# A change to a kernel

A Trainium2 kernel in raw Bass. Each change is traced through the code before it is run; then its result is given, and at the end why.

## The inputs

From the reference program:

~~~python
D_MODEL = 2048
BATCH = 1
SEQ = 256
DEPTH = 2
MEM_LEN = 256
HEAD_DIM = 128
RET_HEADS = 4
RET_WIDTH = RET_HEADS * HEAD_DIM
RET_CHUNK = 128
MLA_HEADS = 4
MLA_NOPE = 128
MLA_ROPE = 64
MLA_V = 128
MLA_Q_RANK = 384
MLA_KV_RANK = 128
MLA_WIDTH = MLA_HEADS * MLA_V
ATTN_BLOCK = 128
MLSTM_HEADS = 4
MLSTM_WIDTH = MLSTM_HEADS * HEAD_DIM
MLSTM_CHUNK = 128
CONV_WIDTH = 4
MEM_HEADS = 4
MEM_WIDTH = MEM_HEADS * HEAD_DIM
MIX_WIDTH = RET_WIDTH + MLA_WIDTH + MLSTM_WIDTH + MEM_WIDTH
ROPE_THETA = 10000.0
LN_EPS = 1e-5
RMS_EPS = 1e-6
DEEPNORM_ALPHA = (2 * DEPTH) ** 0.25
DEEPNORM_BETA = (8 * DEPTH) ** -0.25
IN_SPLITS = (RET_WIDTH, RET_WIDTH, RET_WIDTH,
             MLA_Q_RANK, MLA_KV_RANK, MLA_ROPE,
             MLSTM_WIDTH, MLSTM_WIDTH, MLSTM_WIDTH,
             MLSTM_HEADS, MLSTM_HEADS,
             MEM_WIDTH,
             MIX_WIDTH)
IN_WIDTH = sum(IN_SPLITS)
kernel_name = "hymba_ret_mla_mlstm_deepnorm"
_drawn_inputs = setup_inputs
def setup_inputs(seed: int = 0) -> dict:
    key = jax.random.key(seed)
    ks = jax.random.split(key, 24)
    f32 = jnp.float32
    def nrm(k, shape, std):
        return jax.random.normal(k, shape, f32) * std
    def gain(k, shape):
        return 1.0 + 0.02 * jax.random.normal(k, shape, f32)
    L = DEPTH
    return {
        "x": nrm(ks[0], (BATCH, SEQ, D_MODEL), 1.0),
        "mem": nrm(ks[1], (BATCH, MEM_LEN, D_MODEL), 1.0),
        "positions": jnp.tile(jnp.arange(SEQ, dtype=jnp.int32)[None, :], (BATCH, 1)),
        "w_in": nrm(ks[2], (L, D_MODEL, IN_WIDTH), D_MODEL ** -0.5),
        "ret_norm_g": gain(ks[3], (L, RET_WIDTH)),
        "mla_q_norm_g": gain(ks[4], (L, MLA_Q_RANK)),
        "mla_w_uq": nrm(ks[5], (L, MLA_Q_RANK, MLA_HEADS * (MLA_NOPE + MLA_ROPE)), MLA_Q_RANK ** -0.5),
        "mla_kv_norm_g": gain(ks[6], (L, MLA_KV_RANK)),
        "mla_w_ukv": nrm(ks[7], (L, MLA_KV_RANK, MLA_HEADS * (MLA_NOPE + MLA_V)), MLA_KV_RANK ** -0.5),
        "ml_conv_w": nrm(ks[8], (L, CONV_WIDTH, MLSTM_WIDTH), CONV_WIDTH ** -0.5),
        "ml_conv_b": nrm(ks[9], (L, MLSTM_WIDTH), 0.02),
        "ml_w_q": nrm(ks[10], (L, MLSTM_HEADS, HEAD_DIM, HEAD_DIM), HEAD_DIM ** -0.5),
        "ml_w_k": nrm(ks[11], (L, MLSTM_HEADS, HEAD_DIM, HEAD_DIM), HEAD_DIM ** -0.5),
        "ml_i_bias": nrm(ks[12], (L, MLSTM_HEADS), 0.1),
        "ml_f_bias": jnp.linspace(3.0, 6.0, MLSTM_HEADS, dtype=f32)[None, :] + nrm(ks[13], (L, MLSTM_HEADS), 0.1),
        "ml_skip": gain(ks[14], (L, MLSTM_WIDTH)),
        "ml_norm_g": gain(ks[15], (L, MLSTM_WIDTH)),
        "w_mem_kv": nrm(ks[16], (L, D_MODEL, 2 * MEM_WIDTH), D_MODEL ** -0.5),
        "w_out": nrm(ks[17], (L, MIX_WIDTH, D_MODEL), DEEPNORM_BETA * MIX_WIDTH ** -0.5),
        "ln_g": gain(ks[18], (L, D_MODEL)),
        "ln_b": nrm(ks[19], (L, D_MODEL), 0.02),
    }
def setup_inputs(seed=0):
    import zlib
    import numpy as np
    out = dict(_drawn_inputs(seed))
    spreads = {}
    factors = {'mem': 3.695,
     'ret_norm_g': 8.0,
     'mla_q_norm_g': 8.0,
     'mla_kv_norm_g': 8.0,
     'ml_conv_b': 8.0,
     'ml_i_bias': 64.0,
     'ml_skip': 23.343,
     'ml_norm_g': 8.0,
     'w_mem_kv': 3.553}
    for name, (base, spread) in spreads.items():
        noise = np.random.default_rng([zlib.crc32(name.encode()), seed]).standard_normal(out[name].shape)
        drawn = base * np.exp(spread * noise) if base else spread * noise
        out[name] = __import__('jax').numpy.asarray(drawn.astype(out[name].dtype))
    for name, factor in factors.items():
        out[name] = (out[name] * factor).astype(out[name].dtype)
    return out
~~~

## The kernel

This version passes the check below. Parts that the changes do not touch are left out, as marked.

~~~python
from contextlib import ExitStack
import numpy as np
import concourse.bass as bass
from concourse import mybir
F32 = mybir.dt.float32
F32R = mybir.dt.float32r
I32 = mybir.dt.int32
ALU = mybir.AluOpType
ACT = mybir.ActivationFunctionType
AX = mybir.AxisListType
P = 128
DEPTH = 2
D_MODEL = 2048
SEQ = 256
MEM_LEN = 256
HEADS = 4
HD = 128
NOPE, ROT = 128, 64
QRANK, KVRANK = 384, 128
TAPS = 4
NT = SEQ // P
KT = D_MODEL // P
GROUPS = 4
W = HEADS * HD
# ... lines 25 to 33 left out
_names = ("rq", "rk", "rv", "aq", "akv", "ape", "lx", "lv", "lo", "li", "lf", "cq", "z")
COL = dict(zip(_names, np.concatenate([[0], np.cumsum(_sizes)[:-1]]).tolist()))
AKV_W = 256
SMALL = AKV_W - KVRANK
C_GATE, C_CQ = ROT, ROT + 2 * HEADS
QHEAD = SMALL - C_CQ
# ... lines 40 to 48 stand in the diff
CI = {c[0]: i for i, c in enumerate(CHUNKS)}
OUT0 = CI["out0"]
# ... lines 51 to 53 left out
SPAN = [KT // 2 if layout == "feat" else KT for _, _, layout in CHUNKS]
# ... lines 55 to 64 left out
RING = 5
# ... lines 66 to 74 left out
FR, FM = HD // 2, ROT // 2
# ... lines 76 to 78 left out
def _put(table, slot, *step):
    table.setdefault(slot, []).append(step)
for _j in range(8):
# ... lines 82 to 100 left out
for _j in range(8):
# ... lines 102 to 104 left out
    if _j:
        _put(FIRST_ACT, 2 * _j - 1, "m_hi", _j + 1)
_put(FIRST_ACT, 0, "m_hi", 1)
_put(FIRST_ACT, 44, "rotary", 0)
for _h in range(HEADS):
    _put(ACT_AT, (76, 80, 86, 92)[_h], "mem_exp", _h)
# ... lines 111 to 133 stand in the diff
    _put(LATER_DVE, 21 + 2 * _j, "x_lo", _j)
    _put(FIRST_DVE, 16 + 2 * _j, "x_lo", _j)
# ... lines 136 to 142 stand in the diff
    _put(DVE_AT, (76, 80, 86, 92)[_h], "mem_max", _h)
    _put(DVE_AT, (78, 82, 88, 94)[_h], "mem_norm", _h)
    _put(DVE_AT, 85 + 6 * _h + _h // 2, "lo", "mem_pT", _h)
    _put(DVE_AT, 158 + 6 * _h, "mla_max", _h)
    _put(DVE_AT, 162 + 6 * _h, "mla_norm", _h)
# ... lines 148 to 160 stand in the diff
        (111, "ml_gap", 0), (112, "ml_gap", 1), (119, "ml_gap", 2), (120, "ml_gap", 3),
        (115, "ml_weigh", 0), (117, "ml_weigh", 1), (124, "ml_weigh", 2), (126, "ml_weigh", 3), (126, "skip", 0),
        (127, "ml_out", 0), (128, "ml_out", 1), (132, "ml_out", 2), (134, "ml_out", 3),
        (136, "cell_gate", 0), (137, "cell_gate", 1), (139, "cell_stats", 0), (140, "cell_stats", 1),
        (142, "cell_norm", 0), (144, "cell_norm", 1), (145, "turn", "cell"),
        (137, "q_rope", 0), (138, "q_rope", 1), (139, "turn_rotary", 0),
        (162, "cellT", 0), (168, "cellT", 1),
        (148, "rope_rq", 0), (150, "rope_rq", 1), (152, "turn", "rq"),
# ... lines 169 to 184 stand in the diff
    _put(LATER_ACT, _t, "kept_hi", _n)
    _put(LATER_DVE, _t + 1, "kept_lo", _n)
for _k in range(3):
    _put(ACT_AT, 48 + _k, "wuq", _k)
    _put(DVE_AT, 49 + _k, "lo", "wuq", _k)
_put(ACT_AT, 121, "cqT", 0)
# ... lines 191 to 220 left out
    def __init__(self, sem, per_layer, before=0, step=1):
        self.sem, self.per_layer, self.before, self.step = sem, per_layer, before, step
    def at(self, layer, i):
        return layer * (self.per_layer * self.step) + (self.before + i + 1) * self.step
def build_trunk(nc, a, out):
    ctx = ExitStack()
    with ctx:
        def sb(name, shape, dt=F32):
            return ctx.enter_context(nc.sbuf_tensor(name, shape, dt))
        def signal(name, per_layer, before=0, step=1):
            return Signal(ctx.enter_context(nc.semaphore(name)), per_layer, before, step)
# ... lines 232 to 244 left out
        Y = sb("Y", [P, KT * SEQ])
        raw = sb("raw", [P, RAW, 2 * 512])
        hi, lo = sb("hi", [P, RING, 512], F32R), sb("lo", [P, RING, 512], F32R)
# ... lines 248 to 258 left out
        B, Br = zip(*(row_of[i] for i in range(10)))
# ... lines 260 to 285 left out
        heads = lambda buf: buf[:, 0:1024].rearrange("p (h t) -> p h t", h=HEADS)
# ... lines 287 to 295 left out
        cell = B[5][:, 0:1024].rearrange("p (i w) -> p i w", i=NT)
# ... lines 297 to 313 left out
        yT = Y[:, :].rearrange("p (k t) -> p k t", k=KT)
        junk = tmp
        turn_from = {"c": B[7][:, 0:1024], "cell": B[5][:, 0:1024], "rq": Y[:, 1024:2048], "rk": Y[:, 2048:3072],
                     "ret": Y[:, 0:1024]}
        squares = {"c": B[8][:, 0:1024], "cell": B[6][:, 0:1024], "rq": Y[:, 0:1024], "rk": Y[:, 3072:4096],
                   "ret": B[7][:, 0:1024]}
        turn_to = {"c": B[7][:, 0:1024], "cell": B[5][:, 0:1024], "rq": B[0][:, 0:1024], "rk": B[8][:, 0:1024],
                   "ret": B[8][:, 0:1024]}
        squares["rot"], turn_to["rot"] = B[3][:, 0:6 * P], B[8][:, 0:6 * P]
# ... lines 323 to 328 stand in the diff
            return turn_to[name].rearrange("p (a i j r) -> p j i a r", a=4, i=NT, j=4)[:, j]
        early = [Br[i][:, :].rearrange("p (a k t) -> p a k t", a=2, k=2) for i in (1, 2, 3, 0)]
        def y_part(part, j):
            if j < len(early):
                return early[j][:, part, :, :]
            return (xh, xl)[part][:, OUT_ORDER[2 * j]:OUT_ORDER[2 * j] + 2, :]
# ... lines 335 to 337 left out
        acc = ctx.enter_context(nc.psum_tensor("acc", [P, 2, 2, 512], F32))
        work = ctx.enter_context(nc.psum_tensor("work", [P, NBANK, 512], F32))
        raw_full = [signal(f"raw_full{s}", PAIRS // RAW, step=16) for s in range(RAW)]
        hi_done = signal("hi_done", SLOTS)
# ... lines 342 to 348 stand in the diff
        bank_read = [signal(f"bank_read{b}", 0, before=1) for b in range(NBANK)]
        memb_in = [signal(f"mem_in{q}", 0, step=16) for q in range(len(MEM_PIECES))]
# ... lines 351 to 358 left out
        angles, tables = signal("angles", 0), signal("tables", 0)
# ... lines 360 to 365 left out
        x_hi, x_lo = signal("x_hi", 8), signal("x_lo", 8)
        y_hi, y_lo = signal("y_hi", 8), signal("y_lo", 8)
# ... lines 368 to 384 left out
        ret_var, ret_pow = signal("ret_var", 2), signal("ret_pow", 2)
        ln_var, ln_mean, ln_pow = signal("ln_var", 1), signal("ln_mean", 1), signal("ln_pow", 1)
# ... lines 387 to 393 stand in the diff
        c_scaled, keys_turned = signal("c_scaled", 2), signal("keys_turned", 2)
        alone = signal("alone", 0)
# ... lines 396 to 401 left out
        def wait_turned(eng, l, name):
            eng.wait_ge(turn_in[name].sem, turn_in[name].at(l, 0))
        def stand_alone(eng):
            eng.sem_inc(alone.sem, 1)
# ... lines 406 to 420 left out
        def wait_read(eng, l, *jobs):
            last = {}
            for job in jobs:
                b, u = bank_of(l, job)
                last[b] = max(u, last.get(b, 0))
            for b, u in last.items():
                eng.wait_ge(bank_read[b].sem, bank_read[b].at(0, u))
        def free_bank(l, *job):
            return bank_read[bank_of(l, job)[0]].sem
        def wait_chunk(eng, l, c):
            eng.wait_ge(tile_used.sem, tile_used.at(l, SLOT_AT[c + 1] - 1))
        def acc_turn(l, c):
            return divmod(l * LAST + c, 2)
        def wait_acc_free(eng, l, c):
            n, p = acc_turn(l, c)
            eng.wait_ge(acc_read[p].sem, acc_read[p].at(0, 2 * n - 1))
        def wait_acc_read(eng, l, c, halves=2):
            n, p = acc_turn(l, c)
            eng.wait_ge(acc_read[p].sem, acc_read[p].at(0, 2 * n + halves - 1))
        def acc_sem(l, name):
# ... lines 441 to 456 stand in the diff
                    place[:, 2304:3072].rearrange("p (k t) -> p k t", k=3))
        uq_low = (Yr[:, 1024:3328].rearrange("p (k h e) -> p k h e", k=3, h=HEADS),
                  Br[8][:, 0:768].rearrange("p (k t) -> p k t", k=3))
        def operand(l, name, i):
# ... lines 461 to 467 left out
            if name == "ckvT":
# ... lines 469 to 475 stand in the diff
        block = ctx.enter_context(nc.Block())
        def load_x(eng, cb):
            eng.dma_start(X[:, :, cb * 512:(cb + 1) * 512],
                          a["x"][:, cb * 512:(cb + 1) * 512].rearrange("(i p) n -> p i n", p=P))\
                .then_inc(x_in[cb].sem, 16)
# ... lines 481 to 488 left out
        def _(sp):
            for l in range(DEPTH):
                for m in range(PAIRS):
# ... lines 492 to 494 left out
                    src = a["w"][l:l + 1, at:at + 2 * P * w].rearrange("o (p n) -> p (o n)", p=P)
                    if l == 0 and m == 0:
                        sp.dma_start(raw[:, 0, 0:w], src[:, 0:w]).then_inc(raw_head.sem, 16)
                        sp.dma_start(raw[:, 0, w:2 * w], src[:, w:2 * w]).then_inc(raw_full[0].sem, 16)
                    else:
                        sp.dma_start(raw[:, m % RAW, 0:2 * w], src).then_inc(raw_full[m % RAW].sem, 16)
# ... lines 501 to 505 left out
                    if l == 0 and m in (5, 6, 7, 8):
                        q = m - 5
                        sp.dma_start(Y[:, q * 1024:(q + 1) * 1024], a["x_t"][:, q * 1024:(q + 1) * 1024])\
# ... lines 509 to 511 left out
                        sp.dma_start(freq[:, :], a["freq"]).then_inc(rotary_in.sem, 16)
                    if l == 0 and m == 14:
# ... lines 514 to 522 stand in the diff
                    if m == 22:
                        if l == 0:
                            sp.wait_ge(x_lo.sem, x_lo.at(0, 7))
                        else:
                            sp.wait_ge(y_lo.sem, y_lo.at(l - 1, 7))
                        sp.dma_start(Y[:, 0:1024], a["wukv"][l:l + 1, :].rearrange("o (p n) -> p (o n)", p=P))\
# ... lines 529 to 536 stand in the diff
                        sp.wait_ge(scan_done.sem, scan_done.at(l, 0))
                        sp.dma_start(a["mrow"], row[1]).then_inc(mrow_out.sem, 16)
# ... lines 539 to 543 left out
                    if m in TURN_OUT_AT:
                        name = TURN_OUT_AT[m]
                        sp.wait_ge(squared[name].sem, squared[name].at(l, squared[name].per_layer - 1))
                        sp.dma_start(a["turn"][TURNS.index(name), :, 0:TURN_COLS[name]], squares[name]).then_inc(turn_out[name].sem, 16)
# ... lines 548 to 553 stand in the diff
                            wait_job(sp, l, ("mla_qn", 1))
                        n = TURN_COLS[name] // 4
                        for b in range(4):
                            sp.dma_start(turn_to[name][b * 32:(b + 1) * 32, :].rearrange("c (a n) -> c a n", a=4),
                                         a["turn"][TURNS.index(name), :, b * n:(b + 1) * n]
                                         .rearrange("(a c) n -> c a n", a=4)).then_inc(turn_in[name].sem, 16)
                    if l == DEPTH - 1 and m in (130, 132, 134, 136):
                        q = (m - 130) // 2
                        sp.wait_ge(gated.sem, gated.at(l, 7))
# ... lines 563 to 566 left out
                    if l == DEPTH - 1 and m == 140:
                        sp.wait_ge(y_lo.sem, y_lo.at(l, 7))
# ... lines 569 to 587 left out
        def _(pool):
# ... lines 589 to 611 left out
        def _(act):
# ... lines 613 to 621 left out
            def m_hi(n):
                k, part = mem_part(n)
                q = max(q for q, (first, _) in enumerate(MEM_PIECES) if first <= k.start)
                act.wait_ge(memb_in[q].sem, 16)
                act.activation(mh[:, k, :], part, ACT.Copy).then_inc(mem_hi.sem, 1)
            m_hi(0)
            for l in range(DEPTH):
# ... lines 629 to 635 left out
                def rotary(_):
# ... lines 637 to 639 left out
                    act.activation(sin[:, 1, :, :], angle[:, 0, :, :], ACT.Sin).then_inc(tables.sem, 1)
# ... lines 641 to 652 left out
                def y_hi_(j):
# ... lines 654 to 658 left out
                    act.wait_ge(gated.sem, gated.at(l, j))
                    act.activation(y_part(0, j), yT[:, k:k + 2, :], ACT.Copy).then_inc(y_hi.sem, 1)
# ... lines 661 to 666 left out
                def hi_of(name):
                    def go(i):
# ... lines 669 to 673 left out
                        elif name == "wuq":
                            act.wait_ge(mlaw_in.sem, mlaw_in.at(l, 1))
# ... lines 676 to 693 stand in the diff
                       .then_inc(lo_part.sem, 1)
                def mem_exp(h):
# ... lines 696 to 709 left out
                def silu_conv(q):
# ... lines 711 to 714 left out
                def akv(i):
                    wait_chunk(act, l, CI["akv"])
# ... lines 717 to 724 left out
                def aq(i):
                    wait_chunk(act, l, CI["aq"])
# ... lines 727 to 740 left out
                def ml_fold(_):
                    wait_job(act, l, ("ml_fold", 0))
                    act.wait_ge(conv_done.sem, conv_done.at(l, 0))
                    act.activation(qk[:, :, :], bank(l, ("ml_fold", 0)).rearrange("p (h d) -> p h d", h=HEADS), ACT.Copy)\
                       .then_inc(free_bank(l, "ml_fold", 0), 1)
# ... lines 746 to 755 left out
                def lv(i):
                    wait_chunk(act, l, CI["lv"])
                    act.wait_ge(ones_done.sem, ones_done.at(l, 0))
                    act.activation(lv1[:, i, :, 0:HD], A(l, "lv", i).rearrange("p (h e) -> p h e", h=HEADS), ACT.Copy)\
                       .then_inc(acc_sem(l, "lv"), 1)
                def lo_(i):
                    wait_chunk(act, l, CI["lo"])
                    act.activation(sigo[:, i, :], A(l, "lo", i), ACT.Sigmoid).then_inc(acc_sem(l, "lo"), 1)
                def rv_(i):
                    wait_chunk(act, l, CI["rv"])
                    if i == 0:
                        act.wait_ge(turn_out["cell"].sem, turn_out["cell"].at(l, 0))
                    act.activation(rv[:, i, :], A(l, "rv", i), ACT.Copy).then_inc(acc_sem(l, "rv"), 1)
                def kpeT(_):
                    wait_turned(act, l, "rot")
# ... lines 771 to 778 left out
                def qrT_(_):
                    wait_turned(act, l, "rot")
                    act.activation(qrT[:, :, :].rearrange("p j (i a r) -> p (j i) a r", i=NT, a=4), rot_blocks[:, 0:4], ACT.Copy)\
                       .then_inc(rotary_turned.sem, 1)
                def rkT_(i):
                    wait_turned(act, l, "rk")
                    act.activation(rkT[:, :, i * P:(i + 1) * P].rearrange("p j (a r) -> p j a r", a=4),
# ... lines 786 to 793 stand in the diff
                         "ml_q": pair("ml_q", lqT), "ml_fold": ml_fold, "softplus": softplus,
                         "gate_floor": gate_floor, "ml_decay": ml_decay, "lv": lv, "lo": lo_, "rv": rv_,
                         "kpeT": kpeT, "mla_kn": pair("mla_kn", knT), "mla_qn": pair("mla_qn", qnT),
                         "mla_v": mla_v, "qrT": qrT_, "rkT": rkT_, "silu": silu, "kept_hi": kept_hi_}
# ... lines 798 to 826 left out
        def _(pe):
            pe.sem_inc(tile_used.sem, RING)
# ... lines 829 to 831 left out
            for l in range(DEPTH):
# ... lines 833 to 837 left out
                def turn(dst, src):
# ... lines 839 to 855 left out
                def mem_scores(h):
                    if h == 0:
                        pe.wait_ge(kq_split.sem, kq_split.at(l, 3))
# ... lines 859 to 872 left out
                def mem_out(q):
                    wait_acc_read(pe, l, CI["memv"])
# ... lines 875 to 883 left out
                def ml_fold(_):
# ... lines 885 to 889 left out
                def ml_q(q):
# ... lines 891 to 920 left out
                def ml_scores(h):
                    if h == 0:
                        wait_read(pe, l, ("ml_q", 0), ("ml_q", 1))
                    causal_scores(take("ml_scores", h), xcT, lqT, h).then_inc(job_done.sem, 1)
# ... lines 925 to 973 left out
                def mla_out(q):
                    wait_read(pe, l, ("mla_v", 0), ("mla_v", 1))
                    wait_turned(pe, l, f"mla{q}")
# ... lines 977 to 985 left out
                def ret_scores(h):
                    if h == 0:
                        wait_turned(pe, l, "rq")
# ... lines 989 to 994 left out
                def ret_out(q):
                    wait_acc_read(pe, l, CI["rv"])
# ... lines 997 to 1011 left out
                for t in range(SLOTS):
# ... lines 1013 to 1024 left out
                    if l == 0 and name == "memv" and k and k in [first for first, _ in MEM_PARTS]:
                        pe.wait_ge(mem_lo.sem, [first for first, _ in MEM_PARTS].index(k) + 1)
                    if l == 0 and t == 0:
                        for h in range(2):
                            part = slice(h * w // 2, (h + 1) * w // 2)
# ... lines 1030 to 1047 left out
                            for i in range(NT):
                                m = pe.matmul(acc[:, p, i, part], ah[:, i * P:(i + 1) * P], lo[:, s, part],
# ... lines 1050 to 1057 stand in the diff
                    if layout == "tok":
                        for i in range(NT):
                            o, q = acc[:, p, i, 0:w], slice(i * P, (i + 1) * P)
                            pe.matmul(o, ah[:, q], hi[:, s, 0:w], start=k == 0, stop=False, skip_group_check=name == "memv")
                            pe.matmul(o, al[:, q], hi[:, s, 0:w], start=False, stop=False, skip_group_check=name == "memv")
# ... lines 1063 to 1115 left out
        def _(dve):
# ... lines 1117 to 1120 left out
            for p in range(2):
                dve.sem_inc(acc_read[p].sem, 2)
            for b in range(NBANK):
                dve.sem_inc(bank_read[b].sem, 1)
            dve.sem_inc(lo_done.sem, 2 * RAW)
# ... lines 1126 to 1138 left out
            def m_lo(n):
                k, part = mem_part(n)
                dve.wait_ge(mem_hi.sem, n + 1)
                dve.tensor_tensor(ml[:, k, :], part, mh[:, k, :].bitcast(F32), ALU.subtract).then_inc(mem_lo.sem, 1)
# ... lines 1143 to 1155 left out
            for l in range(DEPTH):
                def angles_(n):
                    turns, magic = 1.0 / (2.0 * np.pi), 12582912.0
                    if n == 0:
                        dve.wait_ge(rotary_in.sem, 2 * 16)
                        link(dve.tensor_copy(rinv[:, 0, :], pos[:, :]))
                        for i in range(NT):
                            last = dve.tensor_scalar(turn1[:, i, :], freq[:, :], rinv[:, 0, i:i + 1], None, ALU.mult)
# ... lines 1164 to 1169 left out
                    if n in (4, 5, 6):
                        src = turn1.unsqueeze(1).to_broadcast([P, 2, NT, FR + FM]) if n == 4 else angle
# ... lines 1172 to 1175 left out
                def x_lo_(j):
                    dve.wait_ge(x_hi.sem, x_hi.at(l, j))
                    src, part = xT0[:, j, :].rearrange("p (k t) -> p k t", k=2), xh[:, 2 * j:2 * j + 2, :].bitcast(F32)
                    if l:
# ... lines 1180 to 1187 left out
                        src = tmp[:, :].rearrange("p (k t) -> p k t", k=2)
# ... lines 1189 to 1208 left out
                def y_lo_(j):
                    k = OUT_ORDER[2 * j]
                    dve.wait_ge(y_hi.sem, y_hi.at(l, j))
                    dve.tensor_tensor(y_part(1, j), yT[:, k:k + 2, :], y_part(0, j).bitcast(F32),
                                      ALU.subtract).then_inc(y_lo.sem, 1)
                def memv(i):
                    wait_chunk(dve, l, CI["memv"])
                    src, part, rest, free = operand(l, "memv", i)
                    link(dve.tensor_copy(part, src))
                    dve.tensor_tensor(rest, src, part.bitcast(F32), ALU.subtract).then_inc(free, 1)
                def lo_of(name, i):
                    dve.wait_ge(hi_part.sem, hi_part.at(l, HI_STEPS.index((name, i))))
                    src, part, rest, free = operand(l, name, i)
                    dve.tensor_tensor(rest, src, part.bitcast(F32), ALU.subtract).then_inc(free, 1)
                def turn_head(name, h):
                    dve.wait_ge(prob_done.sem, prob_done.at(l, h + (HEADS if name == "mla" else 0)))
                    group = f"{name}{h // 2}"
                    dve.transpose(squares[group].rearrange("p (b g n r) -> p g n b r", b=4, g=2, r=32)[:, h % 2],
                                  prob[:, h % 2, 0:TRI].rearrange("p (n b c) -> p n b c", n=3, b=4))\
                       .then_inc(squared[group].sem, 1)
# ... lines 1229 to 1247 left out
                def conv(s):
                    if s == 0:
# ... lines 1250 to 1252 left out
                        wait_joined(dve, l, "lx", 1)
# ... lines 1254 to 1265 left out
                def turn_rotary(_):
# ... lines 1267 to 1270 left out
                    dve.transpose(to[:, 4:6], krr[:, :, :].rearrange("p i (b c) -> p i b c", b=4)).then_inc(squared["rot"].sem, 1)
# ... lines 1272 to 1277 left out
                def ckv(_):
                    dve.wait_ge(rms_done.sem, rms_done.at(l, 0))
                    for i in range(NT):
                        dve.tensor_scalar(cqn[:, i, QRANK:QRANK + KVRANK], A(l, "akv", i)[:, 0:KVRANK], rms[:, 0, i:i + 1],
                                          None, ALU.mult).then_inc(acc_sem(l, "akv"), 1)
                def cqn_(i):
                    dve.wait_ge(rms_done.sem, rms_done.at(l, 1))
                    dve.tensor_scalar(cqn[:, i, 0:QHEAD], small[:, i, C_CQ:SMALL], rms[:, 1, i:i + 1], None, ALU.mult)
                    dve.tensor_scalar(cqn[:, i, QHEAD:QRANK], A(l, "aq", i)[:, 0:QRANK - QHEAD], rms[:, 1, i:i + 1],
                                      None, ALU.mult).then_inc(acc_sem(l, "aq"), 1)
                    if i:
                        wait_acc_read(dve, l, CI["aq"])
                        wait_acc_read(dve, l, CI["akv"])
                def turn(name):
                    if name == "cell":
                        dve.wait_ge(cell_done.sem, cell_done.at(l, 0))
                    if name == "rq":
# ... lines 1295 to 1303 stand in the diff
                        src = small[:, i, 0:ROT].rearrange("p (a f) -> p a f", a=2)
                        t1 = tmp[:, i * P:i * P + ROT].rearrange("p (a f) -> p a f", a=2)
                        t2 = tmp[:, i * P + ROT:i * P + P].rearrange("p (a f) -> p a f", a=2)
                        dve.tensor_tensor(t1, src, cos[:, i, FR:].unsqueeze(1).to_broadcast([P, 2, FM]), ALU.mult)
                        link(dve.tensor_tensor(t2, src[:, ::-1, :], sin[:, :, i, FR:], ALU.mult))
# ... lines 1309 to 1314 left out
                def gates(_):
                    wait_job(dve, l, ("gateT", 0), ("ml_fold", 0))
# ... lines 1317 to 1320 left out
                    dve.sem_inc(free_bank(l, "gateT", 0), 1)
# ... lines 1322 to 1329 left out
                def skip(_):
                    wait_job(dve, l, ("ml_scores", HEADS - 1))
# ... lines 1332 to 1347 left out
                def ml_gap(h):
# ... lines 1349 to 1352 left out
                    if h >= 2:
                        wait_read(dve, l, ("ml_scores", h - 2))
# ... lines 1355 to 1359 left out
                def ml_weigh(h):
                    wait_job(dve, l, ("ml_scores", h), *([("ml_out", h - 2)] if h >= 2 else []))
                    dve.wait_ge(decay_done.sem, decay_done.at(l, h))
                    dve.scalar_tensor_tensor(probT[:, h % 2, 0:TRI], bank(l, ("ml_scores", h))[:, 0:TRI], HEAD_SCALE,
                                             gap[:, h % 2, :], ALU.mult, ALU.mult).then_inc(free_bank(l, "ml_scores", h), 1)
                def ml_out(h):
                    wait_job(dve, l, ("ml_out", h), ("ml_scores", HEADS - 1))
# ... lines 1367 to 1375 left out
                def cell_gate(i):
                    wait_acc_read(dve, l, CI["lo"])
# ... lines 1378 to 1402 left out
                            m = dve.scalar_tensor_tensor(o, turned_block("cell", h)[:, i], cols[:, C_MLG + h:C_MLG + h + 1], o,
                                                         ALU.mult, ALU.add)
# ... lines 1405 to 1450 left out
                def ret_stats(q):
# ... lines 1452 to 1460 left out
                def ret_norm(q):
# ... lines 1462 to 1470 left out
                def joined_(name, q):
# ... lines 1472 to 1475 left out
                    dve.sem_inc(acc_read[p].sem, 2)
                def gate(g, i):
                    dve.wait_ge(silu_done.sem, silu_done.at(l, 2 * (3 - g) + i))
                    if g == 0:
                        wait_turned(dve, l, "ret")
# ... lines 1481 to 1483 left out
                                m = dve.scalar_tensor_tensor(y, turned_block("ret", h)[:, n], cols[:, C_RETG + h:C_RETG + h + 1],
                                                             y, ALU.mult, ALU.mult)
                        m.then_inc(gated.sem, 1)
                        return
                    src = {3: memo, 2: mls, 1: mlao}[g]
# ... lines 1489 to 1493 left out
                    dve.tensor_tensor(y, y, src[:, 2 * i:2 * i + 2, :], ALU.mult).then_inc(gated.sem, 1)
                def residual(c, *only):
# ... lines 1496 to 1499 left out
                    for i in only or range(NT):
                        xc = X[:, i, OUTCOL[c]:OUTCOL[c] + w]
                        dve.scalar_tensor_tensor(xc, xc, ALPHA, A(l, name, i)[:, 0:w], ALU.mult, ALU.add)\
                           .then_inc(acc_sem(l, name), 1)
# ... lines 1504 to 1532 left out
            for i in range(NT):
# ... lines 1534 to 1559 left out
                else:
                    for b in range(BY_MATMUL):
                        scale(b * w).then_inc(gained.sem, 1)
                    for n in range(BY_MATMUL * w, D_MODEL, w):
                        link(scale(n))
                        dve.wait_ge(ln_pow.sem, ln_pow.at(l, i))
# ... lines 1566 to 1585 stand in the diff
    f = np.float64
    k, q = np.arange(P)[:, None], np.arange(SEQ)[None, :]
# ... lines 1588 to 1598 left out
def kernel(**inputs):
# ... lines 1600 to 1637 left out
    for name, v in arrays.items():
        v = np.ascontiguousarray(v)
        maps[f"in_{name}"] = v
        args[name] = nc.dram_tensor(f"in_{name}", v.shape, mybir.dt.from_np(v.dtype), kind="ExternalInput").ap()
    args["turn"] = nc.dram_tensor("turn", (len(TURNS), P, 4 * SEQ), F32, kind="Internal").ap()
    args["mrow"] = nc.dram_tensor("mrow", (HEADS, SEQ), F32, kind="Internal").ap()
# ... lines 1644 to 1647 left out
~~~

## The check

Each version is built for the chip and then run in the instruction-level simulator with its race detector on. The run must end, and the outputs must be finite and agree with the reference within bounds. A version can fail by a data race, a semaphore race, a deadlock, NaN or inf, wrong values, a read of memory that it has not written, or a refusal by the build. The simulator fills memory that was never written with NaN and refuses most reads of bytes that still belong to an earlier tile.

## Change 1, to the kernel above

~~~diff
--- before.py
+++ after.py
@@ -40,9 +40,10 @@
 FEAT = W // 2
 def _halves(*names):
     return [(f"{n}{q}", FEAT, "feat") for n in names for q in range(2)]
-CHUNKS = [("memv", W, "tok"), *_halves("memk", "lx", "cq"),
+CHUNKS = [("memv", W, "tok"), ("memk", W, "tok"), ("cq", W, "tok"), *_halves("lx"),
           ("akv", AKV_W, "tok"), ("aq", QRANK - QHEAD, "tok"), ("lv", W, "tok"), ("lo", W, "tok"),
-          ("rq", W, "tok"), ("rk", W, "tok"), ("rv", W, "tok"), *_halves("z3_", "z2_", "z1_", "z0_"),
+          ("rq", W, "tok"), ("rk", W, "tok"), ("rv", W, "tok"),
+          ("z3", W, "tok"), ("z2", W, "tok"), ("z1", W, "tok"), *_halves("z0_"),
           ("out0", 512, "tok"), ("out1", 512, "tok"), ("out2", 512, "tok"),
           ("out3", 256, "tok"), ("out4", 256, "tok")]
 NCH = len(CHUNKS)
@@ -111,23 +112,21 @@
     _put(ACT_AT, 84 + 6 * _h + _h // 2, "mem_pT", _h)
     _put(ACT_AT, 160 + 6 * _h, "mla_exp", _h)
 for _s, *_step in [
-        (28, "part", "memk", 0), (36, "part", "memk", 1), (44, "part", "lx", 0), (52, "part", "lx", 1),
-        (60, "part", "cq", 0), (68, "part", "cq", 1),
-        (188, "part", "z3_", 0), (196, "part", "z3_", 1), (204, "part", "z2_", 0), (212, "part", "z2_", 1),
-        (220, "part", "z1_", 0), (228, "part", "z1_", 1), (236, "part", "z0_", 0), (244, "part", "z0_", 1),
-        (30, "memk", 0), (38, "memk", 1),
-        (65, "silu_conv", 0), (66, "silu_conv", 1), (62, "cq", 0), (70, "cq", 1), (84, "akv", 0), (85, "akv", 1),
-        (77, "ml_fold", 0), (93, "ml_q", 0), (94, "ml_q", 1),
+        (60, "part", "lx", 0), (68, "part", "lx", 1),
+        (236, "part", "z0_", 0), (244, "part", "z0_", 1),
+        (50, "memk", 0), (51, "memk", 1),
+        (82, "silu_conv", 0), (83, "silu_conv", 1), (64, "cq", 0), (65, "cq", 1), (84, "akv", 0), (85, "akv", 1),
+        (84, "ml_fold", 0), (93, "ml_q", 0), (94, "ml_q", 1),
         (97, "softplus", 0), (100, "gate_floor", 0), (100, "aq", 0), (101, "aq", 1),
         (111, "ml_decay", 0), (112, "ml_decay", 1), (119, "ml_decay", 2), (120, "ml_decay", 3),
         (116, "lv", 0), (117, "lv", 1), (122, "wukv", 0), (124, "wukv", 1), (126, "ckvT", 0), (132, "lo", 0), (133, "lo", 1),
         (138, "mla_kn", 0), (140, "mla_kn", 1), (141, "mla_qn", 0), (143, "mla_qn", 1),
         (145, "mla_v", 0), (147, "mla_v", 1), (150, "qrT", 0), (151, "kpeT", 0),
         (180, "rv", 0), (181, "rv", 1), (184, "rkT", 0), (186, "rkT", 1),
-        (190, "silu", 3, 0), (198, "silu", 3, 1), (206, "silu", 2, 0), (214, "silu", 2, 1),
-        (222, "silu", 1, 0), (230, "silu", 1, 1), (238, "silu", 0, 0), (246, "silu", 0, 1),
-        (205, "y_hi", 0), (207, "y_hi", 1), (221, "y_hi", 2), (223, "y_hi", 3),
-        (244, "y_hi", 4), (245, "y_hi", 5), (251, "y_hi", 6), (252, "y_hi", 7)]:
+        (208, "silu", 3, 0), (209, "silu", 3, 1), (226, "silu", 2, 0), (227, "silu", 2, 1),
+        (243, "silu", 1, 0), (243, "silu", 1, 1), (245, "silu", 0, 0), (247, "silu", 0, 1),
+        (213, "y_hi", 0), (214, "y_hi", 1), (231, "y_hi", 2), (232, "y_hi", 3),
+        (247, "y_hi", 4), (248, "y_hi", 5), (250, "y_hi", 6), (252, "y_hi", 7)]:
     _put(ACT_AT, _s, *_step)
 DVE_AT = {}
 for _j in range(8):
@@ -136,7 +135,7 @@
     _put(FIRST_DVE, 22 + 2 * _j, "angles", _j)
     if _j > 2:
         _put(FIRST_DVE, 2 * _j - 1, "m_lo", _j + 1)
-    _put(DVE_AT, 54 + _j, "conv", _j)
+    _put(DVE_AT, (70, 71, 72, 73, 74, 75, 77, 79)[_j], "conv", _j)
     _put(LATER_DVE, 225 + 2 * _j, "gain", _j)
     _put(LATER_DVE, 256 + 2 * _j, "offset", _j)
 for _h in range(HEADS):
@@ -148,13 +147,11 @@
     _put(DVE_AT, 163 + 6 * _h, "turn_head", "mla", _h)
 for _s, *_step in [
         (20, "memv", 0), (22, "memv", 1),
-        (29, "joined", "memk", 0), (37, "joined", "memk", 1), (45, "joined", "lx", 0), (53, "joined", "lx", 1),
-        (61, "joined", "cq", 0), (69, "joined", "cq", 1),
-        (189, "joined", "z3_", 0), (197, "joined", "z3_", 1), (205, "joined", "z2_", 0), (213, "joined", "z2_", 1),
-        (221, "joined", "z1_", 0), (229, "joined", "z1_", 1), (237, "joined", "z0_", 0), (245, "joined", "z0_", 1),
+        (36, "turn", "memk"), (52, "turn", "cq"), (196, "turn", "z3"), (213, "turn", "z2"), (229, "turn", "z1"),
+        (61, "joined", "lx", 0), (69, "joined", "lx", 1), (237, "joined", "z0_", 0), (245, "joined", "z0_", 1),
         (99, "mem_out", 0), (110, "mem_out", 1),
         (123, "lo", "wukv", 0), (125, "lo", "wukv", 1), (128, "lo", "ckvT", 0),
-        (31, "lo", "memk", 0), (39, "lo", "memk", 1), (63, "lo", "cq", 0), (71, "lo", "cq", 1),
+        (51, "lo", "memk", 0), (52, "lo", "memk", 1), (65, "lo", "cq", 0), (66, "lo", "cq", 1),
         (86, "rms", 0), (88, "ckv", 0), (89, "kpe_rope", 0),
         (96, "gates", 0), (98, "gate_scan", 0), (100, "ones", 0),
         (102, "rms", 1), (103, "cqn", 0), (104, "cqn", 1), (105, "turn", "c"), (117, "cT", 0), (118, "cT", 1), (109, "gate_cols", 0),
@@ -169,16 +166,19 @@
         (165, "rope_rk", 0), (167, "rope_rk", 1), (170, "turn", "rk"),
         (188, "mla_out", 0), (200, "mla_out", 1),
         (193, "ret_weigh", 0), (195, "ret_weigh", 1), (203, "ret_weigh", 2), (205, "ret_weigh", 3),
-        (202, "ret_stats", 0), (204, "ret_norm", 0), (212, "ret_stats", 1), (214, "ret_norm", 1), (215, "turn", "ret"),
-        (192, "gate", 3, 0), (200, "gate", 3, 1), (208, "gate", 2, 0), (216, "gate", 2, 1),
-        (224, "gate", 1, 0), (232, "gate", 1, 1), (240, "gate", 0, 0), (248, "gate", 0, 1),
-        (206, "y_lo", 0), (208, "y_lo", 1), (222, "y_lo", 2), (224, "y_lo", 3),
-        (244, "y_lo", 4), (245, "y_lo", 5), (251, "y_lo", 6), (252, "y_lo", 7)]:
+        (202, "ret_stats", 0), (204, "ret_norm", 0), (212, "ret_stats", 1), (214, "ret_norm", 1), (216, "turn", "ret"),
+        (210, "gate", 3, 0), (211, "gate", 3, 1), (228, "gate", 2, 0), (230, "gate", 2, 1),
+        (245, "gate", 1, 0), (246, "gate", 1, 1), (247, "gate", 0, 0), (249, "gate", 0, 1),
+        (214, "y_lo", 0), (215, "y_lo", 1), (232, "y_lo", 2), (233, "y_lo", 3),
+        (248, "y_lo", 4), (249, "y_lo", 5), (251, "y_lo", 6), (253, "y_lo", 7)]:
     _put(DVE_AT, _s, *_step)
-TURNS = ("c", "cell", "rq", "rk", "ret", "rot", "mla0", "mla1")
+TURNS = ("c", "cell", "rq", "rk", "ret", "rot", "mla0", "mla1", "memk", "cq", "z3", "z2", "z1")
 TURN_COLS = {n: 6 * P if n == "rot" or n[:3] == "mla" else 4 * SEQ for n in TURNS}
-TURN_OUT_AT = {74: "rot", 57: "c", 77: "cell", 81: "rq", 89: "mla0", 90: "rk", 95: "mla1", 112: "ret"}
-TURN_IN_AT = {76: "rot", 59: "c", 79: "cell", 83: "rq", 92: "mla0", 93: "rk", 98: "mla1", 114: "ret"}
+READ_FROM_ACC = ("memk", "cq", "z3", "z2", "z1")
+TURN_OUT_AT = {23: "memk", 30: "cq", 57: "c", 74: "rot", 77: "cell", 81: "rq", 89: "mla0", 90: "rk", 95: "mla1",
+               102: "z3", 111: "z2", 112: "ret", 119: "z1"}
+TURN_IN_AT = {26: "memk", 33: "cq", 59: "c", 76: "rot", 79: "cell", 83: "rq", 92: "mla0", 93: "rk", 98: "mla1",
+              105: "z3", 114: "z2", 116: "ret", 122: "z1"}
 KEPT_PAIRS = (4, 5, 6, 7, 0, 1, 2, 3)
 KEPT_SLOTS = (270, 272, 274, 278, 280, 282, 284, 286)
 for _n, _t in enumerate(KEPT_SLOTS):
@@ -323,6 +323,14 @@
         rot_blocks = turn_to["rot"].rearrange("p (a n r) -> p n a r", a=4, n=6)
         squares["mla0"], turn_to["mla0"] = Y[:, 1024:1024 + 6 * P], Y[:, 0:6 * P]
         squares["mla1"], turn_to["mla1"] = Y[:, 2048:2048 + 6 * P], B[7][:, 0:6 * P]
+        for g in (3, 2, 1):
+            squares[f"z{g}"], turn_to[f"z{g}"] = Y[:, g * 1024:(g + 1) * 1024], B[5][:, 0:1024]
+        squares["memk"], turn_to["memk"] = B[8][:, 0:1024], B[7][:, 0:1024]
+        squares["cq"], turn_to["cq"] = B[5][:, 0:1024], B[4][:, 0:1024]
+        def turned_tokens(name, i):
+            return turn_to[name].rearrange("p (a i j r) -> p i j a r", a=4, i=NT, j=4)[:, i]
+        def by_square(buf, i):
+            return buf[:, :, i * P:(i + 1) * P].rearrange("p j (a r) -> p j a r", a=4)
         def turned_head(name, h):
             return turn_to[f"{name}{h // 2}"].rearrange("p (a g n r) -> p g n a r", a=4, g=2, r=32)[:, h % 2]
         def turned_block(name, j):
@@ -342,7 +350,7 @@
         lo_done = signal("lo_done", SLOTS, before=2 * RAW)
         tile_used = signal("tile_used", SLOTS, before=RING)
         acc_read = [signal(f"acc_read{p}", 0, before=2) for p in range(2)]
-        joined, lo_part = signal("joined", 14), signal("lo_part", 14)
+        joined, lo_part = signal("joined", 4), signal("lo_part", 4)
         kq_split = signal("kq_split", 4)
         silu_done = signal("silu_done", 8)
         job_done = signal("job_done", 0)
@@ -387,7 +395,7 @@
         ln_done = signal("ln_done", 1)
         gated = signal("gated", 8)
         roped = signal("roped", 4)
-        squared = {n: signal(f"squared_{n}", 2 if n[:3] in ("mem", "mla") else 1) for n in TURNS}
+        squared = {n: signal(f"squared_{n}", 2 if n[:-1] in ("mem", "mla") else 1) for n in TURNS}
         turn_out = {n: signal(f"turn_out_{n}", 1, step=16) for n in TURNS}
         turn_in = {n: signal(f"turn_in_{n}", 1, step=64) for n in TURNS}
         rotary_turned = signal("rotary_turned", 2)
@@ -441,16 +449,13 @@
             return acc_read[acc_turn(l, CI[name])[1]].sem
         def A(l, name, i):
             return acc[:, acc_turn(l, CI[name])[1], i, :]
-        JOINED = [("memk", 0), ("memk", 1), ("lx", 0), ("lx", 1), ("cq", 0), ("cq", 1),
-                  *((f"z{g}_", q) for g in (3, 2, 1, 0) for q in range(2))]
+        JOINED = [("lx", 0), ("lx", 1), ("z0_", 0), ("z0_", 1)]
         def wait_joined(eng, l, name, q):
             eng.wait_ge(joined.sem, joined.at(l, JOINED.index((name, q))))
         def sums(name, q):
             if name == "lx":
                 return LX[:, 2 * q:2 * q + 2, PAD:PAD + SEQ]
-            if name[0] == "z":
-                return yT[:, 4 * int(name[1]) + 2 * q:4 * int(name[1]) + 2 * q + 2, :]
-            return heads({"memk": B[8], "cq": B[5]}[name])[:, 2 * q:2 * q + 2, :]
+            return yT[:, 2 * q:2 * q + 2, :]
         def uq_high(l):
             place = Xr[:, :] if l == 0 else mm[:, KT // 2:, :, :].rearrange("p k a t -> p (k a t)")
             return (place[:, 0:2304].rearrange("p (k h e) -> p k h e", k=3, h=HEADS),
@@ -469,7 +474,7 @@
                 return cT[:, 3, :], ckvp[0], ckvp[1], kv_split.sem
             if name in ("memk", "cq"):
                 h, rest = {"memk": mKT, "cq": cQT}[name]
-                return sums(name, i), h[:, 2 * i:2 * i + 2, :], rest[:, 2 * i:2 * i + 2, :], kq_split.sem
+                return turned_tokens(name, i), by_square(h, i), by_square(rest, i), kq_split.sem
             if name == "mem_pT":
                 return bank(l, (name, i)), pTh[:, i % 2, :], pTl[:, i % 2, :], free_bank(l, name, i)
             return A(l, "memv", i), mV[0][:, i, :], mV[1][:, i, :], acc_sem(l, "memv")
@@ -514,9 +519,9 @@
                         sp.dma_start(ident, a["ident"]).then_inc(ident_in.sem, 16)
                     if l == 0 and m == 16:
                         sp.dma_start(const[:, :], a["const"]).then_inc(const_in.sem, 16)
-                    if l == 0 and m in (99, 101, 103, 105):
+                    if l == 0 and m in (118, 120, 124, 126):
                         wait_job(sp, l, ("mla_qn", 1))
-                        load_x(sp, (m - 99) // 2)
+                        load_x(sp, (118, 120, 124, 126).index(m))
                     if m == 20:
                         sp.dma_start(B[6][:, 0:1024], a["lw"][l:l + 1, :].rearrange("o (p n) -> p (o n)", p=P))\
                           .then_inc(lw_in.sem, 16)
@@ -529,8 +534,8 @@
                           .then_inc(mlaw_in.sem, 16)
                         sp.dma_start(Y[:, 1024:3328], a["wuq"][l:l + 1, :].rearrange("o (p n) -> p (o n)", p=P))\
                           .then_inc(mlaw_in.sem, 16)
-                    if l == 1 and m == 32:
-                        wait_chunk(sp, l, CI["memk1"])
+                    if l == 1 and m == 36:
+                        wait_chunk(sp, l, CI["memk"])
                         sp.dma_start(gb0_place[:, :], a["gb"][0:1, :].partition_broadcast(P).rearrange("p o n -> p (o n)"))\
                           .then_inc(gb0_in.sem, 16)
                     if m == 54:
@@ -548,6 +553,8 @@
                     if m in TURN_IN_AT:
                         name = TURN_IN_AT[m]
                         sp.wait_ge(turn_out[name].sem, turn_out[name].at(l, 0))
+                        if name in ("z2", "z1"):
+                            sp.wait_ge(gated.sem, gated.at(l, 1 if name == "z2" else 3))
                         if name == "mla1":
                             wait_job(sp, l, ("mla_scores", HEADS - 1))
                         if name == "rot":
@@ -676,18 +683,13 @@
                         elif name in ("ckvT", "cqT"):
                             act.wait_ge(c_scaled.sem, c_scaled.at(l, 1))
                         else:
-                            wait_joined(act, l, name, i)
+                            wait_turned(act, l, name)
                         src, part, _, _ = operand(l, name, i)
                         act.activation(part, src, ACT.Copy).then_inc(hi_part.sem, 1)
                     return go
                 def part_(name, q):
                     c = CI[f"{name}{q}"]
                     wait_chunk(act, l, c)
-                    if (name, q) == ("z3_", 0):
-                        wait_read(act, l, ("ml_scores", 3))
-                        act.wait_ge(turn_out["rk"].sem, turn_out["rk"].at(l, 0))
-                    if (name, q) == ("z2_", 0):
-                        act.wait_ge(squared["rk"].sem, squared["rk"].at(l, 0))
                     if (name, q) == ("z0_", 0):
                         act.wait_ge(squared["ret"].sem, squared["ret"].at(l, 0))
                     act.activation(sums(name, q), acc[:, acc_turn(l, c)[1], :, SEQ:2 * SEQ], ACT.Copy)\
@@ -786,8 +788,13 @@
                                    turn_to["rk"].rearrange("p (a i j r) -> p i j a r", a=4, i=NT, j=4)[:, i],
                                    ACT.Copy).then_inc(keys_turned.sem, 1)
                 def silu(g, i):
-                    wait_joined(act, l, f"z{g}_", i)
-                    act.activation(sums(f"z{g}_", i), sums(f"z{g}_", i), ACT.Silu).then_inc(silu_done.sem, 1)
+                    if g == 0:
+                        wait_joined(act, l, "z0_", i)
+                        act.activation(sums("z0_", i), sums("z0_", i), ACT.Silu).then_inc(silu_done.sem, 1)
+                        return
+                    wait_turned(act, l, f"z{g}")
+                    act.activation(by_square(yT[:, 4 * g:4 * g + 4, :], i), turned_tokens(f"z{g}", i), ACT.Silu)\
+                       .then_inc(silu_done.sem, 1)
                 steps = {"m_hi": m_hi, "normalise": normalise, "rotary": rotary, "x_hi": x_hi_, "y_hi": y_hi_, "memk": hi_of("memk"), "wukv": hi_of("wukv"), "ckvT": hi_of("ckvT"), "wuq": hi_of("wuq"), "cqT": hi_of("cqT"),
                          "cq": hi_of("cq"), "part": part_, "mem_exp": mem_exp, "mem_pT": hi_of("mem_pT"),
                          "mla_exp": mla_exp, "silu_conv": silu_conv, "akv": akv, "aq": aq,
@@ -1050,8 +1057,8 @@
                                               start=False, stop=False, skip_group_check=True)
                         m.then_inc(tile_used.sem, 1)
                         continue
-                    if name == "lx0" and k % 2 == 0:
-                        pe.wait_ge(x_lo.sem, x_lo.at(l, k + 1))
+                    if name == "cq" and k % 2 == 0:
+                        pe.wait_ge(x_lo.sem, x_lo.at(l, k // 2))
                     if c == OUT0 and k % 2 == 0:
                         pe.wait_ge(y_lo.sem, y_lo.at(l, k // 2))
                     pe.wait_ge(hi_done.sem, hi_done.at(l, t))
@@ -1295,9 +1302,20 @@
                         wait_job(dve, l, ("mla_v", 1))
                     if name == "ret":
                         dve.wait_ge(ret_normed.sem, ret_normed.at(l, 0))
+                    if name in READ_FROM_ACC:
+                        wait_chunk(dve, l, CI[name])
+                    if name == "cq":
+                        dve.wait_ge(tables.sem, 1)
+                    if name[0] == "z":
+                        last = {"z3": "rk", "z2": "mla1", "z1": "mla0"}[name]
+                        dve.wait_ge(turn_out[last].sem, turn_out[last].at(l, 0))
+                    src = acc[:, acc_turn(l, CI[name])[1], :, :].rearrange("p i n -> p (i n)") if name in READ_FROM_ACC \
+                        else turn_from[name]
                     dve.transpose(squares[name].rearrange("p (b k r) -> p k b r", b=4, r=32),
-                                  turn_from[name].rearrange("p (k b c) -> p k b c", b=4, c=32))\
-                       .then_inc(squared[name].sem, 1)
+                                  src.rearrange("p (k b c) -> p k b c", b=4, c=32)).then_inc(squared[name].sem, 1)
+                    if name in READ_FROM_ACC:
+                        dve.wait_ge(squared[name].sem, squared[name].at(l, 0))
+                        dve.sem_inc(acc_sem(l, name), 2)
                 def kpe_rope(_):
                     dve.wait_ge(tables.sem, 1)
                     for i in range(NT):
@@ -1566,20 +1584,22 @@
                         close(n, n + w)
 def stream_columns(name, w):
     r = lambda at, n: list(range(at, at + n))
-    if name[:4] == "memk":
-        return r(int(name[4:]) * FEAT, FEAT)
+    if name == "memk":
+        return r(0, W)
     if name == "memv":
         return r(W, W)
     if name == "akv":
         return r(COL["akv"], KVRANK + ROT) + r(COL["li"], 2 * HEADS) + r(COL["aq"], QHEAD)
     if name == "aq":
         return r(COL["aq"] + QHEAD, QRANK - QHEAD)
+    if name in ("z3", "z2", "z1"):
+        return r(COL["z"] + int(name[1]) * W, W)
     if name[0] == "z":
         return r(COL["z"] + int(name[1]) * W + int(name[3]) * FEAT, FEAT)
     if name[:3] == "out":
         c = int(name[3:])
         return r(OUTCOL[c], w)
-    if name[:2] in ("lx", "cq"):
+    if name[:2] == "lx":
         return r(COL[name[:2]] + int(name[2]) * FEAT, FEAT)
     return r(COL[name], W)
 def constants():
~~~

### Trace

1. The diff, hunk by hunk.
 - `CHUNKS`: memk, cq, z3, z2, z1 become "tok" chunks of width `W`; lx and z0 stay as "feat" halves; cq moves before lx.
 - `ACT_AT`: part steps remain only for lx and z0_; memk, cq, silu and y_hi steps move.
 - `DVE_AT`: conv moves to 70..79; `turn` is added for memk 36, cq 52, z3 196, z2 213, z1 229; gate and y_lo move.
 - `TURNS`, `TURN_OUT_AT`, `TURN_IN_AT`: five names added, for example memk out at pair 23 and in at pair 26.
 - `squares`, `turn_to`: places in Y, B[8], B[7], B[5], B[4]; helpers `turned_tokens` and `by_square`.
 - `joined` and `lo_part`: 14 become 4 per layer.
 - `squared`: the per-layer test goes from `n[:3]` to `n[:-1]`.
 - `JOINED`, `sums`, `operand`: fewer names; memk and cq read `turn_to`.
 - sync queue: X loads at 118..126; gb0 at pair 36; gated waits for z2 and z1.
 - ACT: `hi_of` waits for the turn; `part_` loses three waits; `silu` gets a turned branch.
 - PE: the x_lo wait goes from lx0 to cq.
 - DVE `turn`: may read `acc`, then wait on its own `squared` and add 2 to the acc semaphore.
 - `stream_columns`: columns for the whole-width names.

2. Slots. `SPAN` gives a "tok" chunk 16 slots and each "feat" half 8, so memk keeps 16 slots in total. memv takes 0..15, memk 16..31, cq 32..47, lx0 48..55, lx1 56..63. `(36, "turn", "memk")` and `(52, "turn", "cq")` follow the ends at 31 and 47. `(60, "part", "lx", 0)` follows 55. The counts agree.

3. x_lo gate. Does cq read xl before it exists? cq has 16 k steps, and `name == "cq" and k % 2 == 0` waits `x_lo.at(l, k // 2)`: k=0 index 0, k=8 index 4, k=14 index 7. `x_lo` covers two k tiles per j (`xh[:, 2 * j:2 * j + 2, :]`). In layer 0 the steps sit at 16..30 on DVE, ahead of slot 32. Closed for ordering.

4. Operands of the new transpose. The source is `acc[:, turn, :, :]` viewed as `p (i n)`: 1024 fp32 over two banks, read by VectorE. The Trainium skill's engine-details page says trn2 can read several PSUM banks with one instruction. The destination B[8] is SBUF, in the same blockwise form as the existing turns. `by_square` and `turned_tokens` have three free dims each, j, a, r, and both hold 4*4*32 = 512 elements per i. No illegal operand appears.

5. acc release for memk. Who frees it? `dve.wait_ge(squared[name].sem, squared[name].at(l, 0))` holds DVE until the transpose has finished, then `dve.sem_inc(acc_sem(l, name), 2)` adds the two increments that one turn of an acc half takes. memv's two steps, one per i, give the same total of 2. The read precedes the release, so this closes.

6. The `squared` semaphores. The line is `squared = {n: signal(f"squared_{n}", 2 if n[:-1] in ("mem", "mla") else 1) for n in TURNS}`. Each name by hand:
 - "c": "" gives 1. "cell": "cel", 1. "rq" and "rk": "r", 1. "ret": "re", 1. "rot": "ro", 1.
 - "mla0", "mla1": "mla", 2. That matches two `turn_head` calls per group.
 - "cq": "c", 1. "z3", "z2", "z1": "z", 1.
 - "memk": "memk"[:-1] is "mem", so 2.
 Does memk get two increments per layer? The writers of `squared` that print are `turn` (one transpose, `.then_inc(squared[name].sem, 1)`), `turn_head` (names `mla0`, `mla1` as group, from `f"{name}{h // 2}"`), and `turn_rotary` ("rot"). `DVE_AT` has one `(36, "turn", "memk")`. So memk gets 1 per layer while its Signal counts 2.

7. What waits on it, with numbers. `Signal.at` is `layer * (per_layer * step) + (before + i + 1) * step`.
 - DVE in layer 0: `squared["memk"].at(0, 0)` = 1. The transpose brings 1; DVE passes.
 - Sync queue in layer 0, m = 23: `sp.wait_ge(squared[name].sem, squared[name].at(l, squared[name].per_layer - 1))` = at(0, 1) = 2. The value is 1.
 Could a second increment come later? Only from the layer 1 turn at slot 36. That needs all of layer 0's slots first.

8. Can layer 0 go on without the sync queue? Its loop issues the weight pairs `raw_full[m % RAW]` in order, with the turns in the same stream. Held at m = 23 it issues no pair beyond that one: slots up to about 47 at two slots per pair, far short of 255 and more. Nor does it reach `TURN_IN_AT` 26, so `turn_in["memk"]` stays 0. ACT at slot 50, `("memk", 0)`, does `wait_turned(act, l, "memk")`, needing 64, and stops. DVE at 51, `("lo", "memk", 0)`, waits for `hi_part` from ACT and stops. PE runs out of tiles. None of these can add to `squared_memk`. The cycle is: sync queue waits for the layer 1 transpose, which waits for weights that the sync queue must send.

9. Does something else fail earlier? Up to the stall, the changed accesses are the memk matmuls into one acc half, the memk transpose into B[8] and cq matmuls into the other acc half. B[8] also held memk's sums before the change, at steps 28 and 36; the whole-width write comes at 36, after `wait_chunk`. The cq acc half is memv's, freed by the two `memv` steps at 20 and 22, whose increments sit on the reading subtractions. Nothing printed leaves those unordered.

10. Later places, briefly. The `cq` turn into B[5] at 52 waits for `tables`, though DVE stops at 51 before it. z3's write waits for `turn_out["rk"]`, the reader of Y[:, 3072:4096]; z2 and z1 wait for the mla1 and mla0 reads of their Y ranges. B[5] is shared by z3, z2 and z1 as `turn_to`, and the incoming z2 waits for `gated.at(l, 1)`, after z3's silu reads. The X loads at 118..126 keep their `mla_qn` wait. These lie beyond the stall and are not reached.

11. Weighing. One fault is certain on every schedule: `"memk"[:-1]` equals "mem", so the sync queue waits for 2 where only 1 arrives, at pair 23 of layer 0. No earlier race, NaN or refusal was found in the printed lines. The forecast is a hang.

Verdict before the run: it deadlocks (chance of passing: 3 in 100).

### Result

The version deadlocked.

~~~text
DeadlockException: Deadlock detected!
simulate(): machine quiescent with 11 timeline(s) still parked — deadlock:
  Core 0: SP waits for DVE, DVE waits for ACT, ACT waits for SP.
  Core 0: SP is stuck at I-115 (DMACopy, kernel.py:552): squared_memk (Sem207) is 1 and must be >= 2. DVE I-10690 (StreamTranspose, kernel.py:1314) would add 1, but comes 966 instructions after I-9188, where DVE is stuck.
  Core 0: DVE is stuck at I-9188 (EventSemaphore, just before kernel.py:1144): hi_done (Sem104) is 48 and must be >= 49. ACT I-1109 (Activation, kernel.py:817) would add 1, but comes 1 instruction after I-1108, where ACT is stuck; 559 more instructions would add to it.
  Core 0: ACT is stuck at I-1108 (EventSemaphore, just before kernel.py:817): raw_full0 (Sem100) is 96 and must be >= 112. SP I-117 (DMACopy, kernel.py:505) would add 16, but comes 1 instruction after I-115, where SP is stuck; 69 more instructions would add to it.
  Core 0: PE is stuck at I-3363 (EventSemaphore, just before kernel.py:1082): hi_done (Sem104) is 48 and must be >=
~~~

## Trying a fix

Steps 6 and 7 found this fault: squared_memk (Sem207) is 1 and SP needs 2, because `n[:-1]` turns "memk" into "mem", counted as 2 per layer while one transpose adds 1. Only the mla groups take two increments, so the count itself must be mended; the wait is right.

~~~diff
--- before.py
+++ after.py
@@ -396,5 +396,5 @@
         gated = signal("gated", 8)
         roped = signal("roped", 4)
-        squared = {n: signal(f"squared_{n}", 2 if n[:-1] in ("mem", "mla") else 1) for n in TURNS}
+        squared = {n: signal(f"squared_{n}", 2 if n[:-1] == "mla" else 1) for n in TURNS}
         turn_out = {n: signal(f"turn_out_{n}", 1, step=16) for n in TURNS}
         turn_in = {n: signal(f"turn_in_{n}", 1, step=64) for n in TURNS}
~~~

With memk counted as 1 per layer, SP waits for 1 in layer 0 and 2 in layer 1, which the single turn of each layer supplies; mla0 and mla1 keep 2. The other names keep 1. The new risk is what the stall hid: reuse of B[7], B[5] and B[4] by the turns, whose other users are partly left out, and the later z turns. The printed waits for those look sufficient, so a pass is likely. Chance of passing: 82 in 100.

The patched version passed the check.

The run confirms that the count for `memk` was the fault and that no second fault hid behind it in the simulator; the patched version was not run on a chip. The patch cures it: no wait, overlap or part of the change is given up, and both mla groups keep 2. The forecast's "look sufficient" for the reused buffers rested partly on left-out lines; the pass supports it for the simulated run. No other printed place needs mending.

## Why change 1 failed

A wait must be reachable by increments that do not themselves depend on that wait. The rule follows from the code and the message. A chip would hang too (not run): the Trainium skill's hang page names unsatisfiable semaphore waits as a cause.

Before the change the test on `n[:3]` would also have matched `memk`, but no name in `TURNS` began with "mem", so only the two mla groups took the count of 2.

The trace in hindsight. The forecast was right, by the real cause: steps 6 and 7 decided it with 2 against 1.

Step 8 is false in "ACT at slot 50, `("memk", 0)`, does `wait_turned(act, l, "memk")`, needing 64, and stops" and in "DVE at 51, `("lo", "memk", 0)`, waits for `hi_part` from ACT and stops". ACT stopped earlier, on raw_full0 (96 where 112 is needed), and DVE on hi_done (48 where 49 is needed): both at the weight tile of slot 48, the first that the sync queue had not sent.

Step 10 repeats it: "DVE stops at 51 before it". DVE had already stopped on hi_done.

The message settles that no earlier failure preceded the stall. Step 10's later turns rest partly on left-out lines; the patched version's pass supports them under the simulator only.

To carry over. When new names join a table whose semaphore counts are computed from the names, evaluate the count for every name and compare it with the increments actually scheduled per layer.
